# A change to a kernel

A Trainium2 kernel in Tile. Each change is traced through the code before it is run; then its result is given, and at the end why.

## The inputs

From the reference program:

~~~python
D_MODEL = 1024
BATCH = 1
SEQ = 512
DEPTH = 2
CTX_LEN = 256
GRID_W = 64
N_MIXERS = 2
EXPAND = 2
D_INNER = EXPAND * D_MODEL
MLSTM_HEADS = 4
MLSTM_HEAD_DIM = D_INNER // MLSTM_HEADS
CHUNK = 64
CONV_K = 3
FOURIER_GROUPS = 8
FOURIER_GROUP_DIM = D_INNER // FOURIER_GROUPS
N_MLSTM_LAYERS = (DEPTH + 1) // 2
N_FOURIER_LAYERS = DEPTH // 2
LAST_MLSTM = ((DEPTH - 1) // N_MIXERS) * N_MIXERS
EPS = 1e-6
kernel_name = "mlstm_fourier_hybrid_dit_prefix"
H = MLSTM_HEADS
DH = MLSTM_HEAD_DIM
_drawn_inputs = setup_inputs
def setup_inputs(seed: int = 0) -> dict:
    key = jax.random.key(seed)
    ks = jax.random.split(key, 24)
    nA, nB, E = N_MLSTM_LAYERS, N_FOURIER_LAYERS, D_INNER
    nrm = jax.random.normal
    return {
        "x": nrm(ks[0], (BATCH, SEQ, D_MODEL), jnp.float32),
        "c": nrm(ks[1], (BATCH, D_MODEL), jnp.float32),
        "ctx": nrm(ks[2], (BATCH, CTX_LEN, D_MODEL), jnp.float32),
        "c_ctx": nrm(ks[3], (D_MODEL,), jnp.float32),
        "norm_g": 1.0 + 0.1 * nrm(ks[4], (DEPTH, D_MODEL), jnp.float32),
        "w_ada": nrm(ks[5], (DEPTH, D_MODEL, 3 * D_MODEL), jnp.float32) * D_MODEL ** -0.5,
        "b_ada": 0.02 * nrm(ks[6], (DEPTH, 3 * D_MODEL), jnp.float32),
        "m_w_in": nrm(ks[7], (nA, D_MODEL, 3 * E), jnp.float32) * D_MODEL ** -0.5,
        "m_conv_w": nrm(ks[8], (nA, CONV_K, CONV_K, 1, E), jnp.float32) / CONV_K,
        "m_conv_b": 0.02 * nrm(ks[9], (nA, E), jnp.float32),
        "m_w_q": nrm(ks[10], (nA, H, DH, DH), jnp.float32) * DH ** -0.5,
        "m_w_k": nrm(ks[11], (nA, H, DH, DH), jnp.float32) * DH ** -0.5,
        "m_w_if": nrm(ks[12], (nA, 2, 3, E, 2 * H), jnp.float32) * (3 * E) ** -0.5,
        "m_b_i": 0.1 * nrm(ks[13], (nA, 2, H), jnp.float32),
        "m_b_f": jnp.linspace(3.0, 6.0, H, dtype=jnp.float32) + 0.1 * nrm(ks[14], (nA, 2, H), jnp.float32),
        "m_ln_w": 1.0 + 0.1 * nrm(ks[15], (nA, E), jnp.float32),
        "m_skip": 1.0 + 0.1 * nrm(ks[16], (nA, E), jnp.float32),
        "m_w_out": nrm(ks[17], (nA, E, D_MODEL), jnp.float32) * E ** -0.5,
        "f_w_in": nrm(ks[18], (nB, D_MODEL, 2 * E), jnp.float32) * D_MODEL ** -0.5,
        "f_w_out": nrm(ks[19], (nB, E, D_MODEL), jnp.float32) * E ** -0.5,
        "norm_f": 1.0 + 0.1 * nrm(ks[20], (D_MODEL,), jnp.float32),
    }
def setup_inputs(seed=0):
    import zlib
    import numpy as np
    out = dict(_drawn_inputs(seed))
    spreads = {}
    factors = {'m_conv_b': 3.11, 'm_b_i': 25.484}
    for name, (base, spread) in spreads.items():
        noise = np.random.default_rng([zlib.crc32(name.encode()), seed]).standard_normal(out[name].shape)
        drawn = base * np.exp(spread * noise) if base else spread * noise
        out[name] = __import__('jax').numpy.asarray(drawn.astype(out[name].dtype))
    for name, factor in factors.items():
        out[name] = (out[name] * factor).astype(out[name].dtype)
    return out
~~~

## The kernel

This version passes the check below. Parts that the changes do not touch are left out, as marked.

~~~python
from contextlib import ExitStack
import numpy as np
import concourse.bass as bass
import concourse.tile as tile
from concourse import mybir
from concourse._compat import with_exitstack
F32 = mybir.dt.float32
F32R = mybir.dt.float32r
AF = mybir.ActivationFunctionType
ALU = mybir.AluOpType
PSUM = bass.MemoryType.PSUM
DRAM = bass.MemoryType.DRAM
P = 128
D = 1024
KD = D // P
NL = 512
NCX = 256
NT = NL + NCX
E = 2048
CT = E // P
H = 4
DH = E // H
GRID_W = 64
GROUPS = 8
GD = E // GROUPS
EPS = 1e-6
NEG = -1e30
ADA_BUFS = 4
C_ID, C_SRG, C_SLI, C_SLF, C_S2, C_MF, C_MR, C_END = 0, 128, 144, 208, 272, 274, 402, 530
def shape_constants():
    c = np.zeros((P, C_END), np.float64)
    c[:, C_ID:C_ID + P] = np.eye(P)
# ... lines 33 to 52 left out
def hybrid_kernel(ctx: ExitStack, tc: tile.TileContext, I, out, dbg=None):
    nc = tc.nc
    te, ve, sc, gp, sy = nc.tensor, nc.vector, nc.scalar, nc.gpsimd, nc.sync
    dbg = dbg or {}
    def pool(name, side=None, space=None, stack=ctx):
        kw = dict(name=name, bufs=1, reuse_waits="tile")
        if side:
            kw["side"] = side
        if space is not None:
            kw["space"] = space
        return stack.enter_context(tc.tile_pool(**kw))
    def f32(ap):
        return ap.bitcast(F32)
    def mm3(ps, lh, ll, rh, rl, start, stop):
        te.matmul(ps, lhsT=lh, rhs=rh, start=start, stop=False)
        te.matmul(ps, lhsT=lh, rhs=rl, start=False, stop=False)
        te.matmul(ps, lhsT=ll, rhs=rh, start=False, stop=stop)
    def split(src, hi, lo, he=None, le=None):
        (sc.copy if he is None else he.tensor_copy)(out=hi, in_=src)
        (le or gp).tensor_tensor(out=lo, in0=src, in1=f32(hi), op=ALU.subtract)
    const = pool("const")
    dram = pool("dram", space=DRAM)
    psum = pool("psum", space=PSUM)
    def ps(tag, bufs, cols=512):
        return psum.tile([P, cols], F32, tag=tag, bufs=bufs, name=tag)
    mm = lambda cols=512: ps("mm", 4, cols)
    tp = lambda cols=512: ps("tp", 2, cols)
    v_d = dram.tile([NT, E], F32, name="v_d")
    xh_d = dram.tile([CT, P, NT], F32, name="xh_d")
    m_d = dram.tile([H, DH, DH], F32, name="m_d")
    g1_d = dram.tile([CT, P, NL], F32, name="g1_d")
    g2_d = dram.tile([CT, P, NL], F32, name="g2_d")
    kap_d = dram.tile([2 * H, NT], F32, name="kap_d")
    cst = const.tile([P, C_END], F32, name="cst")
    sy.dma_start(out=cst, in_=I["cst"])
    ident = cst[:, C_ID:C_ID + P]
    def tr(out_, in_):
        n = in_.shape[0]
        te.transpose(out_, in_=in_, identity=ident[0:n, 0:n])
    ones = const.tile([P, P], F32, name="ones")
    gp.memset(ones, 1.0)
    nhalf = const.tile([P, 1], F32, name="nhalf")
    gp.memset(nhalf, -0.5)
    def rstd_of(dst, src, scale):
        n = src.shape[-1]
        ve.tensor_scalar(out=dst, in0=src, scalar1=scale, scalar2=EPS, op0=ALU.mult, op1=ALU.add)
        gp.tensor_tensor(out=dst, in0=dst, in1=nhalf.broadcast_to([P, n]), op=ALU.pow)
    k2_st = ExitStack()
    K2 = pool("K2", "left", stack=k2_st)
    fold = K2.tile([P, CT, 32], F32, name="fold")
    gp.memset(fold, 0.0)
    wif = K2.tile([P, 3, CT, 32], F32, name="wif")
    gp.memset(wif, 0.0)
    acol = const.tile([P, 2, KD, 2], F32, name="acol")
    a1col = const.tile([P, 2, KD], F32, name="a1col")
    silT = const.tile([P, KD, 32], F32, name="silT")
    gp.memset(silT, 0.0)
    pcol = const.tile([P, 272], F32, name="pcol")
    g0b = const.tile([P, D], F32, name="g0b")
    g1b = const.tile([P, D], F32, name="g1b")
# ... lines 113 to 115 left out
    hhi = [hTp.tile([P, NL], F32R, name=f"hhi{k}") for k in range(KD)]
    hlo = [hTp.tile([P, NL], F32R, name=f"hlo{k}") for k in range(KD)]
    chi = [hCp.tile([P, NCX], F32R, name=f"chi{k}") for k in range(KD)]
    clo = [hCp.tile([P, NCX], F32R, name=f"clo{k}") for k in range(KD)]
    a1_st, a2_st = ExitStack(), ExitStack()
    A1 = pool("A1", "right", stack=a1_st)
    A2 = pool("A2", "left", stack=a2_st)
    def load_q(h):
        w = {}
        for nm in "qk":
            w[nm] = []
            for t in range(4):
                w[nm].append(A1.tile([P, DH], F32, tag=f"w{nm}", bufs=8, name=f"w{nm}"))
                sy.dma_start(out=w[nm][t], in_=I[f"m_w_{nm}"][0, h, t * P:(t + 1) * P, :])
        return w
    wqk = {0: load_q(0)}
    prow = A2.tile([P, P], F32, name="prow")
    prow2 = A2.tile([P, P], F32, name="prow2")
    prow3 = A2.tile([P, P], F32, name="prow3")
    r128 = lambda ap: ap.rearrange("(t p) -> t p", p=P)
    for r0, n, src in (
        (0, 8, r128(I["c"][0])), (8, 8, r128(I["c_ctx"])),
# ... lines 138 to 145 left out
    adaw = lambda: A2.tile([P, D], F32, tag="adaw", bufs=ADA_BUFS, name="adaw")
    wrow = adaw()
    sy.dma_start(out=wrow[0:96, :], in_=I["m_w_if"].rearrange("o r t (c e) g -> (o r t c) (e g)", e=P))
    wqk[1] = load_q(1)
    xs = [A2.tile([P, D], F32, name=f"xs{i}") for i in range(6)]
    for i in range(2):
        sy.dma_start(out=xs[i], in_=I["ctx"][0, i * P:(i + 1) * P, :])
    for i in range(4):
        sy.dma_start(out=xs[2 + i], in_=I["x"][0, i * P:(i + 1) * P, :])
    def ada_load(half):
        w = []
        for k in range(KD):
            w.append(adaw())
            sy.dma_start(out=w[k], in_=I["w_ada"][0, k * P:(k + 1) * P, half * D:(half + 1) * D])
        return w
    NG, BA, CB, LW, SK, CW = 16, 32, 80, 96, 112, 128
    def params():
        pp = tp()
        tr(pp[:, 0:P], prow)
        tr(pp[:, P:2 * P], prow2)
        tr(pp[:, 2 * P:2 * P + 16], prow3[0:16, :])
        ve.tensor_copy(out=pcol, in_=pp[:, 0:272])
        sg_c = A2.tile([P, 16], F32, name="sg_c")
        sc.activation(out=sg_c, in_=pcol[:, 0:16], func=AF.Sigmoid)
        ve.tensor_tensor(out=silT[:, :, 0:2], in0=pcol[:, 0:16].rearrange("p (w k) -> p k w", w=2),
                         in1=sg_c.rearrange("p (w k) -> p k w", w=2), op=ALU.mult)
    def gate_weights():
        wrow_v = wrow[0:96, :].rearrange("c (e g) -> c e g", g=8)
        for b in range(2):
            pw = ps("gt", 2)
            for g in range(4):
                tr(pw[:, 96 * g:96 * g + 96], wrow_v[:, :, 4 * b + g])
            for r in range(2):
                ve.tensor_copy(
                    out=wif.rearrange("p t c j -> p (t c) j")[:, :, 8 * r + 4 * b:8 * r + 4 * b + 4],
                    in_=pw[:, 0:384].rearrange("p (g rc) -> p rc g", g=4)[:, 48 * r:48 * r + 48, :])
        gp.tensor_scalar(out=wif[:, 1], in0=wif[:, 1], scalar1=DH ** -0.5, scalar2=None, op0=ALU.mult)
    def token_norms():
        ss = A2.tile([P, 6], F32, name="ss")
        rs = A2.tile([P, 6], F32, name="rs")
        for i in range(6):
            junk = A2.tile([P, D], mybir.dt.bfloat16, tag="junk", name="junk")
            sc.activation(out=junk, in_=xs[i], func=AF.Square, accum_out=ss[:, i:i + 1])
        rstd_of(rs, ss, 1.0 / D)
        for i in range(6):
            ve.tensor_scalar(out=xs[i], in0=xs[i], scalar1=rs[:, i:i + 1], scalar2=None, op0=ALU.mult)
    def ada_half(half, w):
        pr = [ps("gt", 2) for _ in range(2)]
        for k in range(KD):
            g = k % 4
            for j in range(2):
                te.matmul(pr[j][32 * g:32 * g + 32, :], lhsT=silT[:, k, :], rhs=w[k][:, 512 * j:512 * j + 512],
                          start=(k < 4), stop=(k >= 4), skip_group_check=True)
            if k == 3:
                yield
        rows = A2.tile([P, D], F32, name="rows")
        for j in range(2):
            sc.copy(out=rows[:, 512 * j:512 * j + 512], in_=pr[j])
        dps = ps("gt", 2)
        for t in range(KD):
            te.matmul(dps[:, 2 * t:2 * t + 2], lhsT=rows[:, P * t:P * t + P], rhs=cst[:, C_S2:C_S2 + 2], start=True, stop=True)
        ve.tensor_tensor(out=acol[:, half], in0=dps[:, 0:16].rearrange("p (k w) -> p k w", w=2), op=ALU.add,
                         in1=pcol[:, BA + 8 * half:BA + 8 * half + 8].unsqueeze(2).broadcast_to([P, KD, 2]))
        if half == 1:
            ve.scalar_tensor_tensor(out=acol[:, 1], in0=acol[:, 1], scalar=1.0, op0=ALU.add, op1=ALU.mult,
                                    in1=pcol[:, NG:NG + 8].unsqueeze(2).broadcast_to([P, KD, 2]))
        yield
    def h_tile(k):
        pl, pc = ps("gt", 2), ps("gt", 2)
        for i in range(2):
            tr(pc[:, i * P:(i + 1) * P], xs[i][:, k * P:(k + 1) * P])
        for i in range(4):
            tr(pl[:, i * P:(i + 1) * P], xs[2 + i][:, k * P:(k + 1) * P])
        raw = A2.tile([P, NT], F32, tag="hraw", bufs=2, name="hraw")
        sc.activation(out=raw[:, 0:NCX], in_=pc[:, 0:NCX], func=AF.Identity,
                      scale=acol[:, 1, k, 1:2], bias=acol[:, 0, k, 1:2])
        sc.activation(out=raw[:, NCX:], in_=pl, func=AF.Identity,
                      scale=acol[:, 1, k, 0:1], bias=acol[:, 0, k, 0:1])
        split(raw[:, 0:NCX], chi[k], clo[k], ve, ve)
        split(raw[:, NCX:], hhi[k], hlo[k], ve, ve)
    def m_head(h):
        w = wqk[h]
        pm = [mm() for _ in range(4)]
        raws, T = {"q": [], "k": []}, {}
        def turn(et):
            for nm in "qk":
                raw = A1.tile([P, DH], F32, tag=f"w{nm}T", bufs=4, name=f"w{nm}T")
                hi = A1.tile([P, DH], F32R, tag=f"w{nm}Th", bufs=3, name=f"w{nm}Th")
                lo = A1.tile([P, DH], F32R, tag=f"w{nm}Tl", bufs=3, name=f"w{nm}Tl")
                pt = tp()
                for dt in range(4):
                    tr(pt[:, dt * P:(dt + 1) * P], w[nm][dt][:, et * P:(et + 1) * P])
                sc.copy(out=raw, in_=pt)
                split(raw, hi, lo, ve, gp)
                raws[nm].append(raw)
                T[nm, et] = (hi, lo)
        def product(et):
            q, k = T["q", et], T["k", et]
            for dt in range(4):
                c = slice(dt * P, (dt + 1) * P)
                mm3(pm[dt], q[0][:, c], q[1][:, c], k[0], k[1], et == 0, et == 3)
        turn(0)
        yield
        for et in range(1, 4):
            turn(et)
            product(et - 1)
            yield
        product(3)
        for dt in range(4):
            mst = A1.tile([P, DH], F32, tag="mst", bufs=2, name="mst")
            sc.activation(out=mst, in_=pm[dt], func=AF.Copy, scale=DH ** -0.5)
            sc.dma_start(out=m_d[h, dt * P:(dt + 1) * P, :], in_=mst)
        fp = ps("gt", 2)
        for i, nm in enumerate("qk"):
            for et in range(4):
                te.matmul(fp[32 * et:32 * et + 32, :], lhsT=wif[:, i, 4 * h + et, :], rhs=raws[nm][et],
                          start=(i == 0), stop=(i == 1), skip_group_check=True)
        fsb = A1.tile([P, DH], F32, name="fsb")
        sc.copy(out=fsb, in_=fp)
        fc = ps("gt", 2)
        for dt in range(4):
            te.matmul(fc[:, 16 * dt:16 * dt + 16], lhsT=fsb[:, dt * P:(dt + 1) * P],
                      rhs=cst[:, C_SRG:C_SRG + 16], start=True, stop=True)
        ve.tensor_copy(out=fold[:, 4 * h:4 * h + 4, 0:16], in_=fc[:, 0:64].rearrange("p (t j) -> p t j", j=16))
        yield
    g = m_head(0)
    next(g)
    params()
    next(g)
    gate_weights()
    for _ in g:
        pass
    token_norms()
    aw = ada_load(0)
    wqk[2] = load_q(2)
    g, a = m_head(1), ada_half(0, aw)
    for _ in range(3):
        next(g)
    next(a)
    for _ in g:
        pass
    next(a)
    aw = ada_load(1)
    wqk[3] = load_q(3)
    g, a = m_head(2), ada_half(1, aw)
    for _ in range(2):
        next(g)
    next(a)
    for _ in range(2):
        next(g)
    next(a)
    for _ in g:
        pass
    g = m_head(3)
    next(g)
    for q in range(4):
        h_tile(2 * q)
        h_tile(2 * q + 1)
        if q < 3:
            next(g)
    a2_st.close()
    b1_st, b2_st, b3_st = ExitStack(), ExitStack(), ExitStack()
    WP = pool("WP", "left", stack=b1_st)
    def wchunk(src, c0, even_odd=False):
        raw = WP.tile([P, KD, 256], F32, tag="wraw", bufs=2, name="wraw")
        hi = WP.tile([P, KD, 256], F32R, tag="whi", bufs=2, name="whi")
        lo = WP.tile([P, KD, 256], F32R, tag="wlo", bufs=2, name="wlo")
        sy.dma_start(out=raw, in_=src[:, c0:c0 + 256].rearrange("(k p) c -> p k c", p=P))
        for q in range(2):
            if even_odd:
                split(raw[:, :, q::2], hi[:, :, P * q:P * q + P], lo[:, :, P * q:P * q + P])
            else:
                split(raw[:, 4 * q:4 * q + 4], hi[:, 4 * q:4 * q + 4], lo[:, 4 * q:4 * q + 4])
        return hi, lo
    w_in = I["m_w_in"][0]
    w_first = wchunk(w_in, 0)
    for _ in g:
        pass
    a1_st.close()
    BT = pool("BT", "right", stack=b2_st)
    BZ = pool("BZ", "left", stack=b3_st)
    gl, gc = ps("gt", 2), ps("gt", 2)
    xh_of = {}
    def xm_pair(u):
        hi, lo = wchunk(w_in, 256 * u) if u else w_first
        vst = BT.tile([P, 6, 256], F32, tag="vst", bufs=1, name="vst")
        xmT, xh = [], []
        for q in range(2):
            ct = 2 * u + q
            pl, pc = mm(), mm()
            for k in range(KD):
                lh, ll = hi[:, k, q * P:(q + 1) * P], lo[:, k, q * P:(q + 1) * P]
                st, sp = k == 0, k == KD - 1
                te.matmul(pl, lhsT=lh, rhs=hhi[k], start=st, stop=False)
                te.matmul(pc[:, 0:NCX], lhsT=lh, rhs=chi[k], start=st, stop=False)
                te.matmul(pl, lhsT=lh, rhs=hlo[k], start=False, stop=False)
                te.matmul(pc[:, 0:NCX], lhsT=lh, rhs=clo[k], start=False, stop=False)
                te.matmul(pl, lhsT=ll, rhs=hhi[k], start=False, stop=sp)
                te.matmul(pc[:, 0:NCX], lhsT=ll, rhs=chi[k], start=False, stop=sp)
            xm = BT.tile([P, NT], F32, tag="xm", bufs=3, name="xm")
            sc.copy(out=xm[:, NCX:], in_=pl)
            sc.copy(out=xm[:, 0:NCX], in_=pc[:, 0:NCX])
            xmT.append(xm)
            acc = BT.tile([P, NT], F32, tag="acc", bufs=2, name="acc")
            tap = lambda t: pcol[:, CW + 16 * t + ct:CW + 16 * t + ct + 1]
            ve.tensor_scalar(out=acc, in0=xm, scalar1=tap(4), scalar2=pcol[:, CB + ct:CB + ct + 1],
                             op0=ALU.mult, op1=ALU.add)
            xg = xm[:, NCX:].rearrange("p (r c) -> p r c", c=GRID_W)
            ag = acc[:, NCX:].rearrange("p (r c) -> p r c", c=GRID_W)
            R = NL // GRID_W
            for dx in (-1, 1):
                o0, o1 = max(0, -dx), NCX - max(0, dx)
                ve.scalar_tensor_tensor(out=acc[:, o0:o1], in0=xm[:, o0 + dx:o1 + dx], scalar=tap(4 + dx),
                                        in1=acc[:, o0:o1], op0=ALU.mult, op1=ALU.add)
            for dy in (-1, 0, 1):
                for dx in (-1, 0, 1):
                    if dy == 0 and dx == 0:
                        continue
                    r0, r1 = max(0, -dy), R - max(0, dy)
                    o0, o1 = max(0, -dx), GRID_W - max(0, dx)
                    ve.scalar_tensor_tensor(
                        out=ag[:, r0:r1, o0:o1], in0=xg[:, r0 + dy:r1 + dy, o0 + dx:o1 + dx],
                        scalar=tap(4 + 3 * dy + dx), in1=ag[:, r0:r1, o0:o1], op0=ALU.mult, op1=ALU.add)
            sg = BT.tile([P, NT], F32, tag="sg", bufs=1, name="sg")
            sc.activation(out=sg, in_=acc, func=AF.Sigmoid)
            x_ = BZ.tile([P, NT], F32, tag="xh", bufs=5, name="xh")
            ve.tensor_tensor(out=x_, in0=acc, in1=sg, op=ALU.mult)
            sc.dma_start(out=xh_d[ct], in_=x_)
            xh.append(x_)
            xh_of[ct] = x_
        return u, xmT, xh, vst
    def xm_finish(u, xmT, xh, vst):
        for dst, c0, n in ((gl, NCX, NL), (gc, 0, NCX)):
            for g in range(4):
                ct = 2 * u + g // 2
                lhs = fold[:, ct, :] if g % 2 == 0 else wif[:, 2, ct, :]
                rhs = (xh if g % 2 == 0 else xmT)[g // 2]
                te.matmul(dst[32 * g:32 * g + 32, 0:n], lhsT=lhs, rhs=rhs[:, c0:c0 + n],
                          start=(u == 0), stop=(u == 7), skip_group_check=True)
        for t in range(3):
            pv = tp()
            for i in range(2):
                for q in range(2):
                    tr(pv[:, 256 * i + P * q:256 * i + P * q + P], xmT[q][:, (2 * t + i) * P:(2 * t + i + 1) * P])
            sc.copy(out=vst[:, 2 * t:2 * t + 2, :], in_=pv.rearrange("p (i c) -> p i c", i=2))
        sc.dma_start(out=v_d[:, 256 * u:256 * u + 256].rearrange("(t p) c -> p t c", p=P), in_=vst)
    def oz_pair(u):
        ohi, olo = wchunk(w_in, E + 256 * u)
        zhi, zlo = wchunk(w_in, 2 * E + 256 * u)
        for q in range(2):
            ct = 2 * u + q
            po = mm()
            for k in range(KD):
                mm3(po, ohi[:, k, q * P:(q + 1) * P], olo[:, k, q * P:(q + 1) * P],
                    hhi[k], hlo[k], k == 0, k == KD - 1)
            so = BZ.tile([P, NL], F32, tag="so", bufs=2, name="so")
            sc.activation(out=so, in_=po, func=AF.Sigmoid)
            pz = mm()
            for k in range(KD):
                mm3(pz, zhi[:, k, q * P:(q + 1) * P], zlo[:, k, q * P:(q + 1) * P],
                    hhi[k], hlo[k], k == 0, k == KD - 1)
            sz = BZ.tile([P, NL], F32, tag="sz", bufs=2, name="sz")
            sc.activation(out=sz, in_=pz, func=AF.Sigmoid)
            ve.tensor_tensor(out=sz, in0=pz, in1=sz, op=ALU.mult)
            g1 = BZ.tile([P, NL], F32, tag="g1", bufs=2, name="g1")
            g2 = BZ.tile([P, NL], F32, tag="g2", bufs=2, name="g2")
            ve.scalar_tensor_tensor(out=g1, in0=so, scalar=pcol[:, LW + ct:LW + ct + 1], in1=sz, op0=ALU.mult, op1=ALU.mult)
            ve.scalar_tensor_tensor(out=g2, in0=xh_of.pop(ct)[:, NCX:], scalar=pcol[:, SK + ct:SK + ct + 1], in1=sz,
                                    op0=ALU.mult, op1=ALU.mult)
            sc.dma_start(out=g1_d[ct], in_=g1)
            sc.dma_start(out=g2_d[ct], in_=g2)
    ada_jobs = ((0, 2 * D, g0b), (1, 0, 0), (1, D, 1), (1, 2 * D, g1b))
    ada_acc = [None]
    ada_i = 0
    def ada_step(i):
        j, k = divmod(i, KD)
        layer, c0, dst = ada_jobs[j]
        w = BT.tile([P, D], F32, tag="adw", bufs=2, name="adw")
        sy.dma_start(out=w, in_=I["w_ada"][layer, k * P:(k + 1) * P, c0:c0 + D])
        s_ = silT[:, k, 0:1]
        if k == 0:
            ada_acc[0] = BT.tile([P, D], F32, tag="adacc", bufs=1, name="adacc")
            ve.tensor_scalar(out=ada_acc[0], in0=w, scalar1=s_, scalar2=None, op0=ALU.mult)
        else:
            ve.scalar_tensor_tensor(out=ada_acc[0], in0=w, scalar=s_, in1=ada_acc[0], op0=ALU.mult, op1=ALU.add)
        if k < KD - 1:
            return
        acc = ada_acc[0]
        if dst in (0, 1):
            pa = tp()
            for t in range(KD):
                te.matmul(pa[:, 2 * t:2 * t + 2], lhsT=acc[:, t * P:(t + 1) * P], rhs=ones[:, 0:2], start=True, stop=True)
            ve.tensor_tensor(out=a1col[:, dst], in0=pa[:, 0:16].rearrange("p (k w) -> p k w", w=2)[:, :, 0],
                             in1=pcol[:, BA + 24 + 8 * dst:BA + 32 + 8 * dst], op=ALU.add)
            if dst == 1:
                ve.scalar_tensor_tensor(out=a1col[:, 1], in0=a1col[:, 1], scalar=1.0, in1=pcol[:, NG + 8:NG + 16],
                                        op0=ALU.add, op1=ALU.mult)
            return
        sy.dma_start(out=dst, in_=I["b_ada"][layer, 2 * D:3 * D].partition_broadcast(P))
        for q in range(2):
            pg = tp()
            te.matmul(pg, lhsT=ones, rhs=acc[:, 512 * q:512 * q + 512], start=True, stop=True)
            ve.tensor_tensor(out=dst[:, 512 * q:512 * q + 512], in0=pg, in1=dst[:, 512 * q:512 * q + 512], op=ALU.add)
    for u in range(7):
        fin = xm_pair(u)
        if u:
            oz_pair(u - 1)
        xm_finish(*fin)
        for i in range(5 if u < 4 else 4):
            ada_step(ada_i)
            ada_i += 1
    fin = xm_pair(7)
    oz_pair(6)
    xm_finish(*fin)
    gsb = K2.tile([P, NT], F32, name="gsb")
    ve.tensor_copy(out=gsb[:, 0:NCX], in_=gc[:, 0:NCX])
    sc.copy(out=gsb[:, NCX:], in_=gl)
    b2_st.close()
    hC_st.close()
    c2_st = ExitStack()
    AE = pool("AE", "right", stack=c2_st)
    c1_st = ExitStack()
    GA = pool("GA", "right", stack=c1_st)
    NR = 64
    bif = GA.tile([NR, 2], F32, name="bif")
    gp.memset(bif, 0.0)
    for r in range(2):
        for j, nm in enumerate(("m_b_i", "m_b_f")):
            sy.dma_start(out=bif[32 * r:32 * r + H, j:j + 1], in_=I[nm][0, r, :].unsqueeze(1))
    msk = GA.tile([NR, NT], F32, name="msk")
    gp.memset(msk, 1.0)
    gp.memset(msk.rearrange("p (c j) -> p c j", j=P)[:, :, 0:1], 0.0)
    li = GA.tile([NR, NT], F32, name="li")
    lf = GA.tile([NR, NT], F32, name="lf")
    for j, (dst, c0) in enumerate(((li, C_SLI), (lf, C_SLF))):
        for a, n in ((0, NCX), (NCX, NL)):
            pg = mm()
            te.matmul(pg[0:NR, 0:n], lhsT=cst[:, c0:c0 + NR], rhs=gsb[:, a:a + n], start=True, stop=True)
            ve.tensor_scalar(out=dst[0:32, a:a + n], in0=pg[0:32, 0:n], scalar1=bif[0:32, j:j + 1], scalar2=None, op0=ALU.add)
            ve.tensor_scalar(out=dst[32:64, a:a + n], in0=pg[32:64, 0:n][:, ::-1], scalar1=bif[32:64, j:j + 1], scalar2=None,
                             op0=ALU.add)
    ab = GA.tile([NR, NT], F32, tag="abk", name="ab")
    sc.activation(out=ab, in_=lf, func=AF.Abs)
    sc.activation(out=ab, in_=ab, func=AF.Exp, scale=-1.0)
    sc.activation(out=ab, in_=ab, func=AF.Ln, bias=1.0)
    ve.scalar_tensor_tensor(out=lf, in0=lf, scalar=0.0, in1=ab, op0=ALU.min, op1=ALU.subtract)
    m = GA.tile([NR, NT], F32, name="m")
    ve.tensor_tensor_scan(out=m, data0=lf, data1=li, initial=0.0, op0=ALU.add, op1=ALU.max)
    bl = GA.tile([NR, NT], F32, name="bl")
    ve.tensor_tensor_scan(out=bl, data0=msk, data1=lf, initial=0.0, op0=ALU.mult, op1=ALU.add)
    kap = GA.tile([NR, NT], F32, tag="abk", name="kap")
    ve.tensor_tensor(out=kap[0:32], in0=li[0:32], in1=bl[0:32], op=ALU.subtract)
    for a, b in ((0, NCX), (NCX, NT)):
        ve.tensor_tensor(out=kap[32:64, a:b], in0=li[32:64, a:b][:, ::-1], in1=bl[32:64, a:b][:, ::-1], op=ALU.subtract)
    for r in range(2):
        sy.dma_start(out=kap_d[H * r:H * r + H, :], in_=kap[32 * r:32 * r + H, :])
    base = GA.tile([NR, NL], F32, name="base")
    mN = GA.tile([NR, NL], F32, name="mN")
    ve.tensor_tensor(out=base[0:32], in0=bl[0:32, NCX:], in1=m[0:32, NCX:], op=ALU.subtract)
    ve.tensor_tensor(out=base[32:64], in0=bl[32:64, NCX:][:, ::-1], in1=m[32:64, NCX:][:, ::-1], op=ALU.subtract)
    ve.tensor_copy(out=mN[0:32], in_=m[0:32, NCX:])
    ve.tensor_copy(out=mN[32:64], in_=m[32:64, NCX:][:, ::-1])
    bt = bl.rearrange("p (c j) -> p c j", j=P)[:, :, P - 1]
    Rs = GA.tile([NR, 4, 6], F32, name="Rs")
    gp.memset(Rs, 0.0)
    ve.tensor_copy(out=Rs[:, 0, 1:2], in_=bt[:, 1:2])
    ve.tensor_tensor(out=Rs[:, 0, 0:1], in0=bt[:, 0:1], in1=bt[:, 1:2], op=ALU.add)
    for d in range(1, 4):
        ve.tensor_tensor(out=Rs[:, d, 0:d + 2], in0=Rs[:, d - 1, 0:d + 2],
                         in1=bt[:, d + 1:d + 2].broadcast_to([NR, d + 2]), op=ALU.add)
    RN = GA.tile([NR, 4, 6], F32, name="RN")
    ve.tensor_copy(out=RN[0:32], in_=Rs[0:32])
    ve.tensor_copy(out=RN[32:64, :, 0:2], in_=Rs[32:64, ::-1, 1::-1])
    ve.tensor_copy(out=RN[32:64, :, 2:6], in_=Rs[32:64, ::-1, 5:1:-1])
    bcol = const.tile([P, 24, 2 * H], F32, name="bcol")
    em = const.tile([P, 4, 2 * H], F32, name="em")
    bcv = bcol.rearrange("p (c b) (r h) -> p c b r h", c=6, r=2)
    for c in range(6):
        bt_c = GA.tile([NR, 4, P], F32, tag="bt_c", bufs=2, name="bt_c")
        ve.tensor_tensor(out=bt_c, in0=base.rearrange("p (b j) -> p b j", j=P),
                         in1=RN[:, :, c:c + 1].broadcast_to([NR, 4, P]), op=ALU.add)
        pb = tp()
        for b in range(4):
            tr(pb[:, NR * b:NR * b + NR], bt_c[:, b, :])
        pbv = pb[:, 0:256].rearrange("p (b r x) -> p b r x", b=4, r=2)
        for r in range(2):
            sc.copy(out=bcv[:, c, :, r], in_=pbv[:, :, r, 0:H])
    pe_ = tp()
    for b in range(4):
        tr(pe_[:, NR * b:NR * b + NR], mN[:, b * P:(b + 1) * P])
    pev = pe_[:, 0:256].rearrange("p (b r x) -> p b r x", b=4, r=2)
    emv = em.rearrange("p b (r h) -> p b r h", r=2)
    for r in range(2):
        sc.activation(out=emv[:, :, r], in_=pev[:, :, r, 0:H], func=AF.Exp, scale=-1.0)
    c1_st.close()
    oz_pair(7)
    b3_st.close()
    b1_st.close()
    hT_st.close()
    k2_st.close()
    y_st, c4_st = ExitStack(), ExitStack()
    YP = pool("YP", "left", stack=y_st)
    AT = pool("AT", "left", stack=c4_st)
    yh = []
    for h in range(H):
        xhh, xhl, th, tl, vhi, vlo = [], [], [], [], [], []
        for k in range(4):
            st = AE.tile([P, NT], F32, tag="st", bufs=3, name="st")
            sy.dma_start(out=st, in_=xh_d[4 * h + k])
            a = AE.tile([P, NT], F32R, tag="xhh", bufs=4, name="xhh")
            b = AE.tile([P, NT], F32R, tag="xhl", bufs=4, name="xhl")
            split(st, a, b)
            xhh.append(a)
            xhl.append(b)
        for dt in range(4):
            st = AE.tile([P, 4, P], F32, tag="ms", bufs=2, name="ms")
            sy.dma_start(out=st, in_=m_d[h].rearrange("(k p) c -> p k c", p=P)[:, :, dt * P:(dt + 1) * P])
            a = AE.tile([P, 4, P], F32R, tag="mh", bufs=2, name="mh")
            b = AE.tile([P, 4, P], F32R, tag="ml", bufs=2, name="ml")
            split(st, a, b, ve)
            pt = mm()
            for k in range(4):
                mm3(pt, a[:, k], b[:, k], xhh[k][:, NCX:], xhl[k][:, NCX:], k == 0, k == 3)
            a = AT.tile([P, NL], F32R, tag="th", bufs=4, name="th")
            b = AT.tile([P, NL], F32R, tag="tl", bufs=4, name="tl")
            split(pt, a, b, None, ve)
            th.append(a)
            tl.append(b)
        kb = AT.tile([P, 2, NT], F32, tag="kb", bufs=1, name="kb")
        kd = AT.tile([P, 2, NL], F32, tag="kd", bufs=1, name="kd")
        for r in range(2):
            sy.dma_start(out=kb[:, r], in_=kap_d[H * r + h, :].partition_broadcast(P))
            mk = cst[:, (C_MF, C_MR)[r]:(C_MF, C_MR)[r] + P].unsqueeze(1).broadcast_to([P, 4, P])
            gp.tensor_tensor(out=kd[:, r].rearrange("p (b s) -> p b s", s=P),
                             in0=kb[:, r, NCX:].rearrange("p (b s) -> p b s", s=P), in1=mk, op=ALU.add)
        for t in range(6):
            st = AE.tile([P, DH], F32, tag="st", bufs=3, name="sv")
            sy.dma_start(out=st, in_=v_d[t * P:(t + 1) * P, h * DH:(h + 1) * DH])
            a = AT.tile([P, DH], F32R, tag="vh", bufs=7, name="vh")
            b = AT.tile([P, DH], F32R, tag="vl", bufs=7, name="vl")
            split(st, a, b)
            vhi.append(a)
            vlo.append(b)
        y = YP.tile([P, 4, NL], F32, name=f"y{h}")
        yh.append(y)
        def scores(b):
            sl, sx = mm(), mm()
            for k in range(4):
                lh, ll = th[k][:, b * P:(b + 1) * P], tl[k][:, b * P:(b + 1) * P]
                st, sp = k == 0, k == 3
                for dst, c0, n in ((sl, NCX, NL), (sx, 0, NCX)):
                    mm3(dst[:, 0:n], lh, ll, xhh[k][:, c0:c0 + n], xhl[k][:, c0:c0 + n], st, sp)
            w = [AT.tile([P, NT], F32, tag=f"w{r}", bufs=2, name=f"w{r}") for r in range(2)]
            for r in range(2):
                for c in range(6):
                    if c >= 2 and (c - 2 > b if r == 0 else c - 2 < b):
                        continue
                    src = kd[:, r, b * P:(b + 1) * P] if c - 2 == b else kb[:, r, c * P:(c + 1) * P]
                    sc.activation(out=w[r][:, c * P:(c + 1) * P], in_=src, func=AF.Exp, bias=bcv[:, c, b, r, h:h + 1])
            lat = ((NCX, NCX + P * (b + 1)), (NCX + P * b, NT))
            den = AT.tile([P, 4], F32, tag="den", bufs=2, name="den")
            for r in range(2):
# ... lines 608 to 616 left out
            p_ = AT.tile([P, NT], F32, tag="p", bufs=2, name="p")
            rf, rr = den[:, 0:1], den[:, 1:2]
            e = lat[0][1]
            ve.tensor_scalar(out=p_[:, 0:e], in0=w[0][:, 0:e], scalar1=rf, scalar2=None, op0=ALU.mult)
            for a0, a1 in ((0, NCX), (e - P, e)):
                ve.scalar_tensor_tensor(out=p_[:, a0:a1], in0=w[1][:, a0:a1], scalar=rr, in1=p_[:, a0:a1],
                                        op0=ALU.mult, op1=ALU.add)
            if e < NT:
                ve.tensor_scalar(out=p_[:, e:], in0=w[1][:, e:], scalar1=rr, scalar2=None, op0=ALU.mult)
            return p_
        def values(b, p_):
            ph = AT.tile([P, 6, P], F32R, tag="ph", bufs=2, name="ph")
            pl = AT.tile([P, 6, P], F32R, tag="pl", bufs=2, name="pl")
            for t0, t1 in ((0, 2), (2, 6)):
                pt = tp()
                for t in range(t0, t1):
                    tr(pt[:, (t - t0) * P:(t - t0 + 1) * P], p_[:, t * P:(t + 1) * P])
                split(pt[:, 0:(t1 - t0) * P], ph[:, t0:t1].rearrange("p t q -> p (t q)"),
                      pl[:, t0:t1].rearrange("p t q -> p (t q)"), None, ve)
            po = ps("gt", 2)
            for t in range(6):
                mm3(po, ph[:, t], pl[:, t], vhi[t], vlo[t], t == 0, t == 5)
            st = AT.tile([P, 6], F32, tag="bst", bufs=2, name="bst")
            ag = AT.tile([P, 4], F32, tag="bag", bufs=2, name="bag")
# ... lines 641 to 644 left out
            hn = AT.tile([P, DH], F32, tag="hn", bufs=2, name="hn")
            sc.activation(out=hn, in_=po, func=AF.Identity, scale=ag[:, 2:3], bias=ag[:, 3:4])
            gg = [AT.tile([P, 4, P], F32, tag=f"gg{i}", bufs=2, name=f"gg{i}") for i in range(2)]
            for i, src in enumerate((g1_d, g2_d)):
                sy.dma_start(out=gg[i], in_=src[4 * h:4 * h + 4, :, b * P:(b + 1) * P].rearrange("c p n -> p c n"))
            pt = tp()
            for c in range(4):
                tr(pt[:, c * P:(c + 1) * P], hn[:, c * P:(c + 1) * P])
            yb = y[:, :, b * P:(b + 1) * P]
            ve.tensor_tensor(out=yb, in0=pt.rearrange("p (c n) -> p c n", c=4), in1=gg[0], op=ALU.mult)
# ... lines 655 to 669 left out
    x1 = [X1.tile([P, D], F32, name=f"x1_{n}") for n in range(4)]
    def out_proj(pl, ysrc, w, gate, res):
        hi, lo = [], []
        for k in range(CT):
            hi.append(pl.tile([P, NL], F32R, name=f"yhi{k}"))
            lo.append(pl.tile([P, NL], F32R, name=f"ylo{k}"))
        for half in range(2):
            cs = slice(512 * half, 512 * half + 512)
            acc = [mm() for _ in range(4)] if half == 0 else [tp(), tp(), ps("gt", 2), ps("gt", 2)]
            for k in range(CT):
                if half == 0:
                    split(ysrc(k), hi[k], lo[k], None, ve)
                raw = pl.tile([P, 512], F32, tag="woraw", bufs=4, name="woraw")
                sy.dma_start(out=raw, in_=w[k * P:(k + 1) * P, cs])
                wh = pl.tile([P, 512], F32R, tag="woh", bufs=3, name="woh")
                wl = pl.tile([P, 512], F32R, tag="wol", bufs=3, name="wol")
# ... lines 686 to 688 left out
            for n in range(4):
                t = pl.tile([P, 512], F32, tag="wot", bufs=2, name="wot")
# ... lines 691 to 693 left out
    MO = pool("MO", "right", stack=d1_st)
# ... lines 695 to 704 left out
    def token_rstd(pl, src, dst):
        for n in range(4):
            junk = pl.tile([P, D], F32, tag="junk", name="junk")
            sc.activation(out=junk, in_=src[n], func=AF.Square, accum_out=dst[:, n:n + 1])
            rstd_of(dst[:, n:n + 1], dst[:, n:n + 1], 1.0 / D)
    fh_st, fn_st = ExitStack(), ExitStack()
    FH = pool("FH", "left", stack=fh_st)
    FN = pool("FN", "right", stack=fn_st)
    cd = FH.tile([P, 2, 2, P], F32, name="cd")
    sy.dma_start(out=cd, in_=I["cdft"])
    cdh = FH.tile([P, 2, 2, P], F32R, name="cdh")
    cdl = FH.tile([P, 2, 2, P], F32R, name="cdl")
    split(cd, cdh, cdl)
    tbh = FN.tile([P, 4, NL], F32R, name="tbh")
    tbl = FN.tile([P, 4, NL], F32R, name="tbl")
    for n in range(4):
        st = FN.tile([P, NL], F32, tag="tbs", bufs=2, name="tbs")
        sy.dma_start(out=st, in_=I["pos"][:, n])
        split(st, tbh[:, n], tbl[:, n])
    rs1 = FN.tile([P, 4], F32, name="rs1")
    token_rstd(FN, x1, rs1)
    xn, xnh, xnl = [], [], []
    for n in range(4):
        a = FN.tile([P, D], F32, name=f"xn{n}")
        ve.tensor_scalar(out=a, in0=x1[n], scalar1=rs1[:, n:n + 1], scalar2=None, op0=ALU.mult)
        b = FN.tile([P, D], F32R, name=f"xnh{n}")
        c = FN.tile([P, D], F32R, name=f"xnl{n}")
# ... lines 732 to 735 left out
    shs = FH.tile([P, KD], F32, name="shs")
    ve.tensor_scalar(out=shs, in0=a1col[:, 0], scalar1=float(np.sqrt(NL)), scalar2=None, op0=ALU.mult)
    Hh, Hl, Zh, Zl = [], [], [], []
    for k in range(KD):
# ... lines 740 to 742 left out
        raw = FN.tile([P, NL], F32, tag="hr", bufs=2, name="hr")
        sc.activation(out=raw, in_=ph, func=AF.Copy, scale=a1col[:, 1, k:k + 1])
        ve.tensor_tensor(out=raw[:, 0:1], in0=raw[:, 0:1], in1=shs[:, k:k + 1], op=ALU.add)
        a, b = FH.tile([P, NL], F32R, name=f"Hh{k}"), FH.tile([P, NL], F32R, name=f"Hl{k}")
# ... lines 747 to 749 left out
    for k in range(KD):
        pt = tp()
        for n in range(4):
            tr(pt[:, n * P:(n + 1) * P], xn[n][:, k * P:(k + 1) * P])
        raw = FN.tile([P, NL], F32, tag="hr", bufs=2, name="hr")
        sc.activation(out=raw, in_=pt, func=AF.Identity, scale=a1col[:, 1, k:k + 1], bias=a1col[:, 0, k:k + 1])
        a, b = FH.tile([P, NL], F32R, name=f"Zh{k}"), FH.tile([P, NL], F32R, name=f"Zl{k}")
# ... lines 757 to 761 left out
    WP = pool("FWP", "left", stack=fw_st)
    fy_st = ExitStack()
    FY = pool("FY", "right", stack=fy_st)
    yz = [FY.tile([P, NL], F32, name=f"yz{k}") for k in range(CT)]
    w_f = I["f_w_in"][0]
    for g in range(GROUPS):
        uh, ul = wchunk(w_f, GD * g, True)
        Uh, Ul = [], []
        for q in range(2):
# ... lines 771 to 773 left out
            a = WP.tile([P, NL], F32R, tag="Uh", bufs=2, name="Uh")
            b = WP.tile([P, NL], F32R, tag="Ul", bufs=2, name="Ul")
# ... lines 776 to 778 left out
        pcs = ps("gt", 2), ps("gt", 2)
# ... lines 780 to 783 left out
        oc = WP.tile([P, 257], F32, tag="oc", bufs=2, name="oc")
        os_ = WP.tile([P, 255], F32, tag="os", bufs=2, name="os")
        sc.copy(out=oc, in_=pcs[1][:, 0:257])
        sc.copy(out=os_, in_=pss[1][:, 1:256])
        ys = []
        for q, op in ((0, ALU.add), (1, ALU.subtract)):
            pc_ = WP.tile([P, 257], F32, tag="pc", bufs=2, name="pc")
            ps_ = WP.tile([P, 257], F32, tag="psn", bufs=2, name="psn")
# ... lines 792 to 794 left out
            y_ = WP.tile([P, NL], F32, tag=f"y{q}", bufs=1, name=f"y{q}")
# ... lines 796 to 799 left out
        for q in range(2):
# ... lines 801 to 803 left out
            sz = WP.tile([P, NL], F32, tag="sz", bufs=2, name="sz")
# ... lines 805 to 809 left out
    FO = pool("FO", "left")
    w_fo = I["f_w_out"][0]
    out_proj(FO, lambda k: yz[k], w_fo, g1b, x1)
    nfb = FO.tile([P, D], F32, name="nfb")
    sy.dma_start(out=nfb, in_=I["norm_f"].partition_broadcast(P))
    rs2 = FO.tile([P, 4], F32, name="rs2")
    token_rstd(FO, x1, rs2)
    for n in range(4):
        o_ = FO.tile([P, D], F32, tag="o", bufs=2, name="o")
        ve.scalar_tensor_tensor(out=o_, in0=x1[n], scalar=rs2[:, n:n + 1], in1=nfb, op0=ALU.mult, op1=ALU.mult)
        sy.dma_start(out=out[0, n * P:(n + 1) * P, :], in_=o_)
    fy_st.close()
_INS = ["x", "c", "ctx", "c_ctx", "norm_g", "w_ada", "b_ada", "m_w_in", "m_conv_w", "m_conv_b", "m_w_q", "m_w_k",
        "m_w_if", "m_b_i", "m_b_f", "m_ln_w", "m_skip", "m_w_out", "f_w_in", "f_w_out", "norm_f"]
_OUT_SHAPE = (1, NL, D)
def kernel(**inputs):
# ... lines 826 to 831 left out
    for n, a in given.items():
        arrays[f"in_{n}_dram"] = a
        aps[n] = nc.dram_tensor(f"in_{n}_dram", a.shape, mybir.dt.from_np(a.dtype), kind="ExternalInput").ap()
    out = nc.dram_tensor("out_0_dram", _OUT_SHAPE, F32, kind="ExternalOutput").ap()
# ... lines 836 to 840 left out
~~~

## The check

Each version is built for the chip and then run in the instruction-level simulator with its race detector on. The run must end, and the outputs must be finite and agree with the reference within bounds. A version can fail by a data race, a semaphore race, a deadlock, NaN or inf, wrong values, a read of memory that it has not written, or a refusal by the build. The simulator fills memory that was never written with NaN and refuses most reads of bytes that still belong to an earlier tile. Tile gives a tile its slot at its first write; tiles of one tag take their slots in the order in which the code first writes them, while other ready work may be reordered; a deadlock over slots is found when the kernel is built.

## Change 1, to the kernel above

~~~diff
--- before.py
+++ after.py
@@ -198,12 +198,13 @@
                           start=(k < 4), stop=(k >= 4), skip_group_check=True)
             if k == 3:
                 yield
-        rows = A2.tile([P, D], F32, name="rows")
+        dps = ps("gt", 2)
         for j in range(2):
-            sc.copy(out=rows[:, 512 * j:512 * j + 512], in_=pr[j])
-        dps = ps("gt", 2)
-        for t in range(KD):
-            te.matmul(dps[:, 2 * t:2 * t + 2], lhsT=rows[:, P * t:P * t + P], rhs=cst[:, C_S2:C_S2 + 2], start=True, stop=True)
+            rows = A2.tile([P, NT], F32, tag="hraw", bufs=2, name="rows")
+            sc.copy(out=rows[:, 0:512], in_=pr[j])
+            for t in range(4):
+                te.matmul(dps[:, 8 * j + 2 * t:8 * j + 2 * t + 2], lhsT=rows[:, P * t:P * t + P], rhs=cst[:, C_S2:C_S2 + 2],
+                          start=True, stop=True)
         ve.tensor_tensor(out=acol[:, half], in0=dps[:, 0:16].rearrange("p (k w) -> p k w", w=2), op=ALU.add,
                          in1=pcol[:, BA + 8 * half:BA + 8 * half + 8].unsqueeze(2).broadcast_to([P, KD, 2]))
         if half == 1:
@@ -223,86 +224,88 @@
                       scale=acol[:, 1, k, 0:1], bias=acol[:, 0, k, 0:1])
         split(raw[:, 0:NCX], chi[k], clo[k], ve, ve)
         split(raw[:, NCX:], hhi[k], hlo[k], ve, ve)
-    def m_head(h):
-        w = wqk[h]
-        pm = [mm() for _ in range(4)]
-        raws, T = {"q": [], "k": []}, {}
-        def turn(et):
-            for nm in "qk":
-                raw = A1.tile([P, DH], F32, tag=f"w{nm}T", bufs=4, name=f"w{nm}T")
-                hi = A1.tile([P, DH], F32R, tag=f"w{nm}Th", bufs=3, name=f"w{nm}Th")
-                lo = A1.tile([P, DH], F32R, tag=f"w{nm}Tl", bufs=3, name=f"w{nm}Tl")
-                pt = tp()
-                for dt in range(4):
-                    tr(pt[:, dt * P:(dt + 1) * P], w[nm][dt][:, et * P:(et + 1) * P])
-                sc.copy(out=raw, in_=pt)
-                split(raw, hi, lo, ve, gp)
-                raws[nm].append(raw)
-                T[nm, et] = (hi, lo)
-        def product(et):
-            q, k = T["q", et], T["k", et]
+    T, raws, pm = {}, {}, {}
+    def turn(h, et):
+        for nm in "qk":
+            raw = A1.tile([P, DH], F32, tag=f"w{nm}T", bufs=5, name=f"w{nm}T")
+            hi = A1.tile([P, DH], F32R, tag=f"w{nm}Th", bufs=3, name=f"w{nm}Th")
+            lo = A1.tile([P, DH], F32R, tag=f"w{nm}Tl", bufs=3, name=f"w{nm}Tl")
+            pt = tp()
             for dt in range(4):
-                c = slice(dt * P, (dt + 1) * P)
-                mm3(pm[dt], q[0][:, c], q[1][:, c], k[0], k[1], et == 0, et == 3)
-        turn(0)
-        yield
-        for et in range(1, 4):
-            turn(et)
-            product(et - 1)
-            yield
-        product(3)
+                tr(pt[:, dt * P:(dt + 1) * P], wqk[h][nm][dt][:, et * P:(et + 1) * P])
+            sc.copy(out=raw, in_=pt)
+            split(raw, hi, lo, ve, gp if nm == "q" else ve)
+            raws[h, nm, et] = raw
+            T[h, nm, et] = (hi, lo)
+    def product(h, et):
+        if et == 0:
+            pm[h] = [mm() for _ in range(4)]
+        q, k = T.pop((h, "q", et)), T.pop((h, "k", et))
         for dt in range(4):
-            mst = A1.tile([P, DH], F32, tag="mst", bufs=2, name="mst")
-            sc.activation(out=mst, in_=pm[dt], func=AF.Copy, scale=DH ** -0.5)
-            sc.dma_start(out=m_d[h, dt * P:(dt + 1) * P, :], in_=mst)
+            c = slice(dt * P, (dt + 1) * P)
+            mm3(pm[h][dt], q[0][:, c], q[1][:, c], k[0], k[1], et == 0, et == 3)
+        if et == 3:
+            for dt in range(4):
+                mst = A1.tile([P, DH], F32, tag="mst", bufs=2, name="mst")
+                sc.activation(out=mst, in_=pm[h][dt], func=AF.Copy, scale=DH ** -0.5)
+                sc.dma_start(out=m_d[h, dt * P:(dt + 1) * P, :], in_=mst)
+    def fold_sum(h):
         fp = ps("gt", 2)
         for i, nm in enumerate("qk"):
             for et in range(4):
-                te.matmul(fp[32 * et:32 * et + 32, :], lhsT=wif[:, i, 4 * h + et, :], rhs=raws[nm][et],
+                te.matmul(fp[32 * et:32 * et + 32, :], lhsT=wif[:, i, 4 * h + et, :], rhs=raws[h, nm, et],
                           start=(i == 0), stop=(i == 1), skip_group_check=True)
         fsb = A1.tile([P, DH], F32, name="fsb")
-        sc.copy(out=fsb, in_=fp)
+        ve.tensor_copy(out=fsb, in_=fp)
+        return fsb
+    def fold_turn(h, fsb):
         fc = ps("gt", 2)
         for dt in range(4):
             te.matmul(fc[:, 16 * dt:16 * dt + 16], lhsT=fsb[:, dt * P:(dt + 1) * P],
                       rhs=cst[:, C_SRG:C_SRG + 16], start=True, stop=True)
         ve.tensor_copy(out=fold[:, 4 * h:4 * h + 4, 0:16], in_=fc[:, 0:64].rearrange("p (t j) -> p t j", j=16))
+    def m_steps():
+        steps = [(h, et) for h in range(H) for et in range(4)]
+        turn(0, 0)
+        f = None
+        for i, (h, et) in enumerate(steps):
+            if i + 1 < len(steps):
+                turn(*steps[i + 1])
+            if et == 0 and h:
+                f = fold_sum(h - 1)
+            product(h, et)
+            if et == 0 and h:
+                fold_turn(h - 1, f)
+            yield
+        fold_turn(H - 1, fold_sum(H - 1))
         yield
-    g = m_head(0)
-    next(g)
+    steps = m_steps()
+    go = lambda n: [next(steps) for _ in range(n)]
+    go(1)
     params()
-    next(g)
+    token_norms()
+    aw0 = ada_load(0)
+    go(1)
     gate_weights()
-    for _ in g:
-        pass
-    token_norms()
-    aw = ada_load(0)
+    go(3)
     wqk[2] = load_q(2)
-    g, a = m_head(1), ada_half(0, aw)
-    for _ in range(3):
-        next(g)
+    aw1 = ada_load(1)
+    go(1)
+    a = ada_half(0, aw0)
     next(a)
-    for _ in g:
-        pass
+    go(2)
     next(a)
-    aw = ada_load(1)
+    go(1)
     wqk[3] = load_q(3)
-    g, a = m_head(2), ada_half(1, aw)
-    for _ in range(2):
-        next(g)
+    a = ada_half(1, aw1)
     next(a)
-    for _ in range(2):
-        next(g)
+    go(2)
     next(a)
-    for _ in g:
-        pass
-    g = m_head(3)
-    next(g)
-    for q in range(4):
-        h_tile(2 * q)
-        h_tile(2 * q + 1)
-        if q < 3:
-            next(g)
+    go(1)
+    for k in range(KD):
+        h_tile(k)
+        if k % 2:
+            go(1)
     a2_st.close()
     b1_st, b2_st, b3_st = ExitStack(), ExitStack(), ExitStack()
     WP = pool("WP", "left", stack=b1_st)
@@ -319,7 +322,7 @@
         return hi, lo
     w_in = I["m_w_in"][0]
     w_first = wchunk(w_in, 0)
-    for _ in g:
+    for _ in steps:
         pass
     a1_st.close()
     BT = pool("BT", "right", stack=b2_st)
@@ -389,9 +392,8 @@
                     tr(pv[:, 256 * i + P * q:256 * i + P * q + P], xmT[q][:, (2 * t + i) * P:(2 * t + i + 1) * P])
             sc.copy(out=vst[:, 2 * t:2 * t + 2, :], in_=pv.rearrange("p (i c) -> p i c", i=2))
         sc.dma_start(out=v_d[:, 256 * u:256 * u + 256].rearrange("(t p) c -> p t c", p=P), in_=vst)
-    def oz_pair(u):
-        ohi, olo = wchunk(w_in, E + 256 * u)
-        zhi, zlo = wchunk(w_in, 2 * E + 256 * u)
+    def oz_pair(u, w=None):
+        (ohi, olo), (zhi, zlo) = w or (wchunk(w_in, E + 256 * u), wchunk(w_in, 2 * E + 256 * u))
         for q in range(2):
             ct = 2 * u + q
             po = mm()
@@ -457,6 +459,7 @@
     fin = xm_pair(7)
     oz_pair(6)
     xm_finish(*fin)
+    w_last = (wchunk(w_in, E + 256 * 7), wchunk(w_in, 2 * E + 256 * 7))
     gsb = K2.tile([P, NT], F32, name="gsb")
     ve.tensor_copy(out=gsb[:, 0:NCX], in_=gc[:, 0:NCX])
     sc.copy(out=gsb[:, NCX:], in_=gl)
@@ -538,7 +541,7 @@
     for r in range(2):
         sc.activation(out=emv[:, :, r], in_=pev[:, :, r, 0:H], func=AF.Exp, scale=-1.0)
     c1_st.close()
-    oz_pair(7)
+    oz_pair(7, w_last)
     b3_st.close()
     b1_st.close()
     hT_st.close()
~~~

### Trace

1. The hunks in order.
 - `ada_half`: one `rows` [P, D] becomes two `rows` [P, NT] of tag `hraw` (bufs 2); `dps` (tag gt) is named before the loop.
 - `m_head` is split into `turn`, `product`, `fold_sum`, `fold_turn`, driven by `m_steps`. Tags wqT/wkT go from 4 to 5 bufs, k's `lo` moves to the Vector engine, and the `fsb` copy moves from Scalar to Vector.
 - Driver: `token_norms`, `ada_load(0)` and `ada_load(1)` come earlier, and `h_tile` interleaves with head 3.
 - `for _ in steps` replaces `for _ in g`.
 - `oz_pair` takes an optional `w`; `w_last` is loaded before the gate phase.

2. `ada_half` indices. For j=0, t=0..3 write dps columns 0..7; for j=1, `8 * j + 2 * t` gives 8..15. Old chunk number 4j+t gave 2(4j+t), the same column. `rows[:, 0:512]` is written and t ≤ 3 reads at most column 511. Every byte read is written, and the 16 dps columns are all covered before `dps[:, 0:16]` is read. Each dps matmul is its own start/stop group. The Trainium skill's PSUM page says a first matmul clears bits over the bank but not data, so earlier columns survive.

3. Can `dps` get a slot? Tag gt has two slots, both held by pr[0] and pr[1]. The first write of dps is the t=0 matmul of j=0, which needs rows from `sc.copy(... in_=pr[0])`. That copy is pr[0]'s last reader, so its bank frees exactly there. pr[1] is in the other bank, so its Scalar copy does not meet the dps writes. For hraw, rows j=0 and j=1 take two slots, freed by their matmuls; `ada_half(1)` and `h_tile` follow in tag order. No cycle.

4. Counting steps. Step i covers (i//4, i%4).
 - `go(1)`: step 0, turns (0,0) and (0,1), product (0,0).
 - `go(1)`: step 1. Then `gate_weights`.
 - `go(3)`: steps 2, 3, 4. Step 3 turns (1,0); step 4 turns (1,1) and folds head 0.
 - `go(1)`: step 5. First `next(a)`; `go(2)`: steps 6 and 7; second `next(a)`.
 - `go(1)`: step 8, folding head 1. Then `load_q(3)`, `next(a)`, steps 9 and 10, `next(a)`, step 11.
 - `h_tile` loop: steps 12 to 15. The remainder folds head 3.

5. Does a fold ask for a gt slot while pr[0] and pr[1] are suspended? The suspended spans hold steps 6–7 and 9–10, whose et values are 2,3 and 1,2. Inside the loop, `fold_sum` runs only at et == 0 (steps 4, 8, 12). gt is never asked for a third live tile there.

6. Are weights named before use? `turn(2, 0)` runs in step 7 and `load_q(2)` is before step 5. `turn(3, 0)` runs in step 11, after `load_q(3)`. With 8 slots per tag, head 2's loads need head 0's tiles, last read by turn (0,3) in step 2. Head 3's need head 1's, last read in step 6. Both closed.

7. Raw tiles with 5 slots. Heads 0's four plus (1,0) fill them. In step 4 `turn(1, 1)` precedes `fold_sum(0)`, so its `sc.copy(out=raw, in_=pt)` needs the slot of raws[0, nm, 0], whose last reader is a later fold matmul. Is this a deadlock? On TensorE the (1,1) transposes go to the two tp banks, freed by the (1,0) copies already on Scalar. The fold matmuls come next and need wif, raws of head 0 and a gt bank. None of those needs the blocked Scalar copy. `gate_weights` evacuates its gt tiles on Vector, and `fsb` is now copied on Vector. The fold completes, raws[0, nm, 0] is freed, the copies go on.

8. The same wait at step 12, in the middle of `h_tile`. `fold_sum(2)` needs gt slots from `h_tile(1)`, released by Scalar activations that stand earlier than the blocked copy. Those need transposes of xs, acol and an hraw slot freed by the dps matmuls of earlier tiles. Nothing there waits on turn (3,1). Step 8: gt is held by dps of half 0, read on Vector, with `rows` copied earlier on Scalar. It also drains.

9. hi/lo with 3 slots. At any step, T for et and et+1 are live, at most two, plus one draining. `T.pop` only drops names. pm: `product(h, 0)` asks for four mm tiles after `product(h-1, 3)` has given their last reads to the mst activations; mm has no other user in this phase. `fsb` has one slot, freed by `fold_turn`, which directly follows in the same step.

10. Order of adaw tiles: wrow, aw0[0..7], aw1[0..7] over 4 slots. aw0[3] needs wrow, released by `gate_weights`, whose transposes need only wrow and ident. aw0[4..7] need the k=0..3 matmuls of the first `next(a)`. Even with the sync queue strictly in code order, load_q(2) stands behind aw0[7], freed after that first half, before step 7's turn. aw1[0..3] need k=4..7 of half 0; aw1[4..7] need k=0..3 of half 1, before step 9. load_q(3) behind them is wanted only in step 11. No cycle arises.

11. Data order elsewhere. `token_norms` reads xs, already loaded, and scales before any `h_tile`. `silT` comes from `params`, before `ada_half`. wif is filled and its k part scaled in `gate_weights`, traced before the first fold in step 4. All 16 products have run before `a2_st.close()`; the last fold uses A1 and K2 tiles and runs before `a1_st.close()`. gl and gc are written only later.

12. New operands. `ve.tensor_copy(out=fsb, in_=fp)` has one PSUM input, allowed for Vector. The k `lo` subtract on Vector reads two SBUF tiles that both start at partition 0, so the differing-quadrant hazard on the skill's Vector page does not arise.

13. Space. A1 grows by 2 × 2048 = 4096 bytes; A2 loses `rows`, 4096 bytes, so their sum is unchanged. When WP joins A1, WP holds 6 × 8192 = 49152. A2 without rows held prow 1536, adaw 16384, xs 24576, junk 2048 and hraw 6144, or 50688 plus small tiles. WP fits where A2 stood.

14. `w_last`. Two chunks fill both slots of wraw, whi and wlo after `oz_pair(6)` has used its own. No other `wchunk` runs before `oz_pair(7, w_last)`, and `b1_st.close()` follows it. At both points the name WP is still the first pool. Columns E+1792 and 2E+1792 equal the old arguments, and the tuple unpacks as (ohi, olo), (zhi, zlo). Values are kept.

15. Weighing. The riskiest new access is the raw slot taken by `turn(h, 1)` before `fold_sum(h - 1)`. It is closed by `ve.tensor_copy(out=fsb, in_=fp)` and by the fold matmuls needing nothing from the waiting Scalar copy. No other place shows a fault, so a pass is expected; the remaining doubt is a slot cycle that the scheduler's reordering might form.

Verdict before the run: it passes the check (chance of passing: 87 in 100).

### Result

The version passed the check.

## Why change 1 passed

A near version deadlocked:

~~~text
DeadlockException: Deadlock detected!
Tile wqT_658 (needed by I-666, InstTensorCopy from kernel.py::235) is waiting for a slot of tag 'wqT' (without tag= or offset=, a tile's tag is its name) of pool 'A1' (bufs=5); all of that tag's slots are held by wqT_380, wqT_426, wqT_513, wqT_557, wqT_591.
Tile wkT_669 (needed by I-677, InstTensorCopy from kernel.py::235) is waiting for a slot of tag 'wkT' (without tag= or offset=, a tile's tag is its name) of pool 'A1' (bufs=5); all of that tag's slots are held by wkT_391, wkT_437, wkT_524, wkT_568, wkT_602.
[cut]
~~~

From that version to this one:

~~~diff
--- before.py
+++ after.py
@@ -199,10 +199,11 @@
             if k == 3:
                 yield
-        rows = adaw()
+        dps = ps("gt", 2)
         for j in range(2):
-            sc.copy(out=rows[:, 512 * j:512 * j + 512], in_=pr[j])
-        dps = ps("gt", 2)
-        for t in range(KD):
-            te.matmul(dps[:, 2 * t:2 * t + 2], lhsT=rows[:, P * t:P * t + P], rhs=cst[:, C_S2:C_S2 + 2], start=True, stop=True)
+            rows = A2.tile([P, NT], F32, tag="hraw", bufs=2, name="rows")
+            sc.copy(out=rows[:, 0:512], in_=pr[j])
+            for t in range(4):
+                te.matmul(dps[:, 8 * j + 2 * t:8 * j + 2 * t + 2], lhsT=rows[:, P * t:P * t + P], rhs=cst[:, C_S2:C_S2 + 2],
+                          start=True, stop=True)
         ve.tensor_tensor(out=acol[:, half], in0=dps[:, 0:16].rearrange("p (k w) -> p k w", w=2), op=ALU.add,
                          in1=pcol[:, BA + 8 * half:BA + 8 * half + 8].unsqueeze(2).broadcast_to([P, KD, 2]))
~~~

The riskiest place is where `ada_half` gets its `rows`. The driver calls `aw1 = ada_load(1)` before `a = ada_half(0, aw0)` is started, so the `adaw` tag (`ADA_BUFS = 4`) is written in the order wrow, aw0's eight, aw1's eight.

The near version's `rows = adaw()` in half 0 stood behind aw1's last tile. aw1's tiles 4 to 7 need slots freed by half 1's k = 0..3 matmuls. Those write two new `gt` tiles, and half 0's `pr` tiles hold both slots until `sc.copy` moves them into `rows`: a closed ring.

The message names only a likely later link. `fold_sum` for head 1 asks for a `gt` slot too, and `turn(2, 1)` stands before it, so the `wqT` and `wkT` tiles of `turn(2, 1)` find all five slots held, likely (1,0) to (1,3) and (2,0).

The line that keeps the passing version right is `rows = A2.tile([P, NT], F32, tag="hraw", bufs=2, name="rows")`: that tag's earlier tiles are freed by `dps` matmuls and, later, by the Vector splits. The kernel before the change gave `rows` a tag of its own and called `ada_load(1)` only after half 0 had ended. The deciding rule, first writes in code order within a tag, comes from the statement of the check; the message supplies the full slots.

On a chip. No chip run of this version is shown, and a pass in the simulator leaves that open.

The trace in hindsight. The forecast was right. Step 3 decided it: `rows` on `hraw` waits only for its own matmuls, and `dps` gets the slot that the first `sc.copy` frees. Step 10 lists the `adaw` order without `rows`, which is the order the near version broke.

Step 9 is false in "`fold_turn`, which directly follows in the same step": for heads 0 to 2, `product(h, et)` with 12 matmuls stands between `fold_sum` and `fold_turn`; only head 3's pair is adjacent. The single `fsb` slot is still freed before the next `fold_sum`. Step 15 is wrong to credit `ve.tensor_copy(out=fsb, in_=fp)` with closing the wait for a raw slot: that copy reads only `fp`, and the raw tiles are freed by the fold matmuls that read them.

The result settles the closing doubt about a slot cycle for this build, and steps 7 and 8 on the fifth raw slot. No step rested on left-out lines.

To carry over. When loads of a shared tag are moved ahead of a generator, write out that tag's first writes in code order and check that no scratch tile of the same tag stands behind as many loads as the tag has slots, all freed only after that scratch is filled.
